# A change to a kernel

A Trainium2 kernel in raw Bass. Each change is traced through the code before it is run; then its result is given, and at the end why.

## The inputs

From the reference program:

~~~python
D_MODEL = 1024
BATCH = 1
SEQ = 512
DEPTH = 2
D_ATTN = 512
ATTN_HEADS = 4
ATTN_QK_DIM = 64
ATTN_V_DIM = 128
Q_BLOCK = 128
REL_BUCKETS = 32
REL_MAX_DISTANCE = 128
SUBLN_EPS = 1e-5
D_HYENA = 512
HYENA_ORDER = 2
HYENA_SHORT_CONV = 3
N_DIRS = 2
FILTER_BANDS = 16
FILTER_EMB = 2 * FILTER_BANDS + 1
FILTER_WIDTH = 64
FAST_DECAY_PCT = 0.3
SLOW_DECAY_PCT = 1.5
DECAY_TARGET = 1e-2
NORM_EPS = 1e-6
FILTER_CH = N_DIRS * HYENA_ORDER * D_HYENA
W_IN_COLS = 4 * D_ATTN + 4 * D_HYENA + 2 * D_MODEL
GDN_HEADS = 4
GDN_DK = 128
GDN_DV = 128
GDN_CHUNK = 64
CONV_K = 4
MLA_HEADS = 8
MLA_Q_LORA = 384
MLA_KV_LORA = 256
MLA_NOPE = 128
MLA_ROPE = 64
MLA_DV = 128
ROPE_THETA = 10000.0
LRU_WIDTH = 512
LRU_BLOCKS = 8
LRU_BW = LRU_WIDTH // LRU_BLOCKS
RG_C = 8.0
RMS_EPS = 1e-6
L2_EPS = 1e-6
GDN_WIDTH = GDN_HEADS * GDN_DV
MLA_WIDTH = MLA_HEADS * MLA_DV
MIX_WIDTH = GDN_WIDTH + MLA_WIDTH + LRU_WIDTH
MLA_QK = MLA_NOPE + MLA_ROPE
IN_WIDTH = sum(IN_SPLITS)
def setup_inputs(seed=0):
    out = dict(first_inputs(seed))
    for name, value in second_inputs(seed + 1).items():
        if name != "x":
            out[name + "_2"] = value
    return out
def setup_inputs(seed=0):
    import zlib
    import numpy as np
    out = dict(_drawn_inputs(seed))
    spreads = {}
    factors = {'conv_b': 6.359,
     'flt_b1': 3.507,
     'flt_b2': 2.712,
     'flt_freq': 8.0,
     'norm_gain_2': 8.0,
     'gdn_out_norm_2': 8.0,
     'mla_q_norm_2': 8.0,
     'mla_kv_norm_2': 8.0,
     'lru_conv_b_2': 4.9,
     'lru_b_r_2': 27.911,
     'lru_b_i_2': 8.0,
     'final_norm_2': 26.775}
    for name, (base, spread) in spreads.items():
        noise = np.random.default_rng([zlib.crc32(name.encode()), seed]).standard_normal(out[name].shape)
        drawn = base * np.exp(spread * noise) if base else spread * noise
        out[name] = __import__('jax').numpy.asarray(drawn.astype(out[name].dtype))
    for name, factor in factors.items():
        out[name] = (out[name] * factor).astype(out[name].dtype)
    return out
~~~

## The kernel

This version passes the check below. Parts that the changes do not touch are left out, as marked.

~~~python
import math
from contextlib import ExitStack
import numpy as np
import concourse.bass as bass
from concourse import mybir
ALU = mybir.AluOpType
ACT = mybir.ActivationFunctionType
AX = mybir.AxisListType
F32 = mybir.dt.float32
F32R = mybir.dt.float32r
P = 128
S = 512
D = 1024
KT = D // P
NT = S // P
DEPTH = 2
NCONST = 5
H = 4
# ... lines 19 to 22 left out
BUCKETS = 32
# ... lines 24 to 32 left out
ROPE = 64
GATES = 32 + H
PAIR = 32 + H
# ... lines 36 to 47 left out
PARTS = {"A0": 0, "M0": 1, "A1": 2, "M1": 3, "B0": 4, "V0": 5, "B1": 6, "V1": 7}
LATE_PARTS = {"M0": 0, "M1": 1, "V0": 2, "V1": 3}
def columns(parts):
    at, n = {}, 0
    for name, k in parts:
        at[name] = n
        n += k
    return at, n
COL_A, NCOL_A = columns([("pre", 8), ("post", 8), ("subln", 1), ("cw", 36), ("cb", 12), ("fb", 8)])
COL_B, NCOL_B = columns([("norm", 8), ("gw", 48), ("gout", 1), ("qn", 3), ("kvn", 2), ("lw", 16), ("lb", 4),
                         ("br", 4), ("bi", 4), ("ap", 4), ("fin", 8)])
CON, NCON = columns([("ident", P), ("incl", P), ("lvl", len(LEVELS) * P), ("neg", P), ("cos", S), ("sin", S),
# ... lines 60 to 71 left out
    BESIDE_LATENT[NT * _h] = [("mz", _h - 1)]
for _h, _n in enumerate((10, 18, 22, 26)):
# ... lines 74 to 86 stand in the diff
            turn, tbs = FILTERS_AFTER.get(j, (0, ()))
            jobs += [("flt", l, turn, tb, d) for tb in tbs for d in range(DIRS)]
# ... lines 89 to 103 left out
            jobs += [("wt", l, h, i)] + ([("o", l, h - 1)] if i == 0 and h else [])
        jobs += [("ga", l, 0), ("o", l, H - 1)]
# ... lines 106 to 114 stand in the diff
        jobs += [("lb", l, j) for j in range(8)] + [("gN", l)]
        jobs += [("gB", l, h, 1) for h in range(H)] + [("mkv", l, 0)]
# ... lines 117 to 130 left out
        for n, (h, i) in enumerate(todo):
            jobs += ([("ms", l, h, i), ("ms", l, *todo[1])] if n == 0 else [])
            jobs += ([("ms", l, *todo[n + 2])] if n + 2 < len(todo) else [])
            jobs += [(g, l, j) for g, j in BESIDE_LATENT[n]]
# ... lines 135 to 141 stand in the diff
    for job in psum_plan():
        g, l, n = job[0], job[1], job[-1]
        if g == "wo2":
            split += [("wo2a", l, m) for m in {0: (0, 1), 1: ()}.get(n, (n,))]
# ... lines 146 to 150 left out
def load_order():
    at = {job: n for n, job in enumerate(psum_plan())}
# ... lines 153 to 158 left out
    for l in range(DEPTH):
        todo += [(at["flt", l, 0, 3, 1] + 0.3, "filter weights", l), (at["u", l, 9] + 0.3, "park", l),
                 (at["iy", l, 0, 3] + 0.3, "unpark", l),
                 (at["iy", l, 1, 3] + 0.3, "bias", l), (at["os", l, H - 1] + 0.3, "x in", f"A{l}"),
                 (at["ps", l] + 0.3, "x out", f"A{l}"), (at["mo", l, MH - 1] + 0.4, "x in", f"B{l}")]
        if l:
            todo += [(at["os", l - 1, H - 1] + 0.4, "layer", l), (at["wo2", l - 1, KT - 1] + 0.3, "x out", f"B{l - 1}")]
    todo += [(at["ps", DEPTH - 1] + 0.2, "gate blocks", 0), (at["mo", 0, MH - 1] + 0.3, "gate blocks", 1)]
    return [what for _, *what in sorted(todo)]
# ... lines 168 to 174 stand in the diff
    "mlp_arg": (DEPTH, 3), "mlp_sb": (DEPTH, 3), "decay": (DEPTH, ORDERS, 4), "pq1": (DEPTH, ORDERS, 4),
    "hg": (DEPTH, ORDERS), "yeo": (DEPTH, ORDERS, 4), "z_out": (DEPTH, ORDERS, 4), "zh_used": (DEPTH, 4),
    "ga_sig": (DEPTH, 2), "gh_sig": (DEPTH, 2), "gated": (DEPTH, KT), "post_sq": (DEPTH, KT),
# ... lines 178 to 187 left out
def program(nc, t):
    ctx = ExitStack()
    with ctx:
        def sb(name, shape):
            return ctx.enter_context(nc.sbuf_tensor(name, shape, F32))
        def sem(name):
            return ctx.enter_context(nc.semaphore(name))
        h_hi = sb("h_hi", [P, KT, S])
        h_lo = sb("h_lo", [P, KT, S])
# ... lines 197 to 199 left out
        wdir = sb("wdir", [P, 2, CHUNK])
        con = sb("con", [P, NCON])
        colA = sb("colA", [P, DEPTH, NCOL_A])
        colB = sb("colB", [P, DEPTH, NCOL_B])
        ones = sb("ones", [P, P])
        onecol = sb("onecol", [P, 2 * H])
# ... lines 206 to 211 stand in the diff
        heads4 = sb("heads4", [H, DEPTH, 2])
        sel = sb("sel", [PAIR, H * P])
        relb = sb("relb", [2 * BUCKETS, H])
        banks = [ctx.enter_context(nc.psum_tensor(f"bank{i}", [P, 512], F32)) for i in range(8)]
        ARENA = 31360
        with nc.sbuf_tensor("arena", [P, ARENA], F32) as arena:
            pass
        def region(plan):
            at, n = {}, 0
# ... lines 221 to 232 left out
        HYENA = 16640
# ... lines 234 to 254 left out
        PH = arena[:, ra["uc"] + 2048:ra["uc"] + 6144].rearrange("p (k s) -> p k s", k=KT)
# ... lines 256 to 293 left out
        xs = {"A0": tiles8(HYENA), "A1": tiles8(HYENA), "B0": tiles8(HYENA), "B1": tiles8(rb["q"]), "F": tiles8(rb["q"])}
        hs = {"A0": tiles8(HYENA + KT * S), "B1": tiles8(rb["q"] + KT * S)}
# ... lines 296 to 303 left out
        onehot = parts_at[0:2 * BUCKETS, 0:1024]
        relw = parts_at[0:2 * BUCKETS, 1024:1536].rearrange("p (h n) -> p h n", h=H)
# ... lines 306 to 308 left out
        rows = typed("rows", rb["spare"], 3 * S)[0:PAIR, :].rearrange("p (n s) -> p n s", n=3)
# ... lines 310 to 312 left out
        ident = con[:, CON["ident"]:CON["ident"] + P]
# ... lines 314 to 316 left out
        sinT = con[:, CON["sin"]:CON["sin"] + S]
        def lvl(n):
# ... lines 319 to 324 stand in the diff
        bank_full = [sem(f"bank_full{n}") for n in range(8)]
        bank_read = [sem(f"bank_read{n}") for n in range(8)]
        PLACE = {job: (n % 8, n // 8 + 1) for n, job in enumerate(psum_plan())}
# ... lines 328 to 330 left out
        x_first = [sem(f"x_first{half}") for half in range(2)]
        x_in, x_out = sem("x_in"), sem("x_out")
# ... lines 333 to 349 left out
        def up(name, *index):
            raised[name] += 1
            assert raised[name] == count(name, *index), (name, index)
            return steps[name]
        def after(name, *index):
            return steps[name], count(name, *index)
        def bank(*job):
            return banks[PLACE[job][0]]
        def filled(*job):
            return bank_full[PLACE[job][0]]
        def full(*job):
            return bank_full[PLACE[job][0]], PLACE[job][1]
        def release(*job):
            return bank_read[PLACE[job][0]]
        def read(*job):
            return bank_read[PLACE[job][0]], PLACE[job][1]
# ... lines 366 to 446 left out
        def _(pe):
            mm = nc.tensor.matmul
            order = iter(psum_plan())
            def take(*job):
                assert next(order) == job, job
                n, turn = PLACE[job]
                if turn > 1:
                    pe.wait_ge(bank_read[n], turn - 1)
                return banks[n]
# ... lines 456 to 460 left out
            def split_tile(*job, parts=None, ps=None):
# ... lines 462 to 477 left out
                for k in range(KT):
                    if parts:
                        pe.wait_ge(*after("h_lo_odd" if k % 2 else "h_lo", LATE_PARTS[parts], k // 2))
# ... lines 481 to 487 left out
                ins.then_inc(filled(*job), 1)
            def split_pair(first, second, parts):
# ... lines 490 to 494 left out
                for k in range(KT):
                    pe.wait_ge(*after("h_hi", PARTS[parts], k))
                    for ps, hi, lo, job in pair_:
                        mm(ps[:, 0:S], hi[:, k, :].bitcast(F32R), h_hi[:, k, :].bitcast(F32R), start=k == 0, stop=False)
                        mm(ps[:, 0:S], lo[:, k, :].bitcast(F32R), h_hi[:, k, :].bitcast(F32R), start=False, stop=False)
                for ps, hi, lo, job in pair_:
                    for k in range(KT):
                        pe.wait_ge(*after("h_rest", parts, k))
# ... lines 503 to 508 stand in the diff
                    pe.wait_ge(*after(*wait))
# ... lines 510 to 529 stand in the diff
                        pe.wait_ge(layer_in, 16 * 5 * (l + 1))
                        pe.wait_ge(ztab_in, 16 * (l + 1))
                        mm(ps[0:FW, 0:S], mlpw[0:EMB, 0:FW], ztab, start=True, stop=True).then_inc(filled("mlp", l, n), 1)
                    else:
                        pe.wait_ge(*after("mlp_sb", l, n - 1))
                        span_ = FW * (DIRS if n == 2 else 1)
                        mm(ps[0:span_, 0:S], mlpw[:, n * FW:n * FW + span_], aT[0:FW, :], start=True, stop=True).then_inc(filled("mlp", l, n), 1)
                def filters(o, tb):
                    for d in range(DIRS):
                        ps = take("flt", l, o, tb, d)
                        rows_ = slice(FW * d, FW * d + FW)
                        mm(ps[:, 0:512], aT[rows_, tb:S:RES],
                           fwo[rows_, :], start=True, stop=True).then_inc(filled("flt", l, o, tb, d), 1)
                def tile(g, j):
# ... lines 544 to 546 left out
                    per, kt, src = {"pa": (2, 4, za), "ph": (2, 4, uc)}[g]
# ... lines 548 to 551 left out
                    ins.then_inc(filled(g, l, j), 1)
# ... lines 553 to 655 left out
                for h in range(H):
                    for j in BEFORE_HEAD_NORM[h]:
                        tile("ga", j)
                    column_sums(("os", l, h), [(tmp[:, h % 2, :], ("o_sq", l, h))])
                for j in BEFORE_HEAD_NORM[H]:
                    tile("ga", j)
                pe.wait_ge(*after("ya", l, H - 1))
                for j in range(KT):
# ... lines 664 to 674 stand in the diff
                        return
                    per, kt, src = {"qn": (2, 3, cq), "qr": (2, 3, cq), "kn": (2, 2, ckv)}[g]
                    ps = take(g, l, j)
                    w = direct_w((g, l, j - j % per), kt)
                    for k in range(kt):
                        ins = mm(ps[:, 0:S], w[:, j % per, k, :], src[:, k, :], start=k == 0, stop=k == kt - 1)
                    ins.then_inc(filled(g, l, j), 1)
# ... lines 682 to 684 left out
                def values_tile(h):
# ... lines 686 to 691 left out
                    ins.then_inc(filled("vv", l, h), 1)
                def row_sums(job, srcs, waits):
                    ps = take(*job)
                    for n, src in enumerate(srcs):
                        pe.wait_ge(*after(*waits[n]))
# ... lines 697 to 700 left out
                    split_tile("lx", l, j)
                for j in range(4):
                    tile("gc", j)
# ... lines 704 to 713 left out
                    tile("gc", j)
                tile("gba")
                for j in range(8, 12):
                    tile("gc", j)
# ... lines 718 to 895 left out
                own = [(oc_hi[:, j, :], oc_rest[:, j, :], ("oc_hi", l, j), ("oc_rest", l, j)) for j in range(4)] + \
# ... lines 897 to 916 left out
                split_tile("wo2", l, 0, parts=f"V{l}", ps=begun[0])
# ... lines 918 to 924 stand in the diff
            steps_done = [0]
            def link(ins):
                steps_done[0] += 1
                ins.then_inc(act_step, 1)
                act.wait_ge(act_step, steps_done[0])
            act.dma_start(onehot_raw, t["onehot"]).then_inc(bias_in, 16)
            act.dma_start(relb[:, :], t["rel_bias"]).then_inc(bias_in, 16)
            def split_weights(n):
                act.wait_ge(raw_in[n % 2], 16 * (n // 2 + 1))
                f = KT * width(split[n])
                a(w_hi[:, n % 2, 0:f].bitcast(F32R), wraw[:, n % 2, 0:f], ACT.Copy).then_inc(hi_done, 1)
# ... lines 936 to 947 left out
            def parts_hi(ph, src, wait):
                for k in range(KT):
                    if ph[0] == "V" and k == 4:
                        follow_half(int(ph[1]), 0)
                    act.wait_ge(*wait(k))
                    a(h_hi[:, k, :].bitcast(F32R), src[:, k, :], ACT.Copy).then_inc(up("h_hi", PARTS[ph], k), 1)
            def load_roots():
                link(a(small[:, 60:61], small[:, 4:5], ACT.Sqrt))
            def squares(ph, x_done):
                if ph in ("B1", "F"):
                    load_roots()
                for k in range(KT):
# ... lines 960 to 992 stand in the diff
                    dst = {"q": qA, "k": kA, "v": vA, "gh": PH, "ga": PA}[g]
                    await_split(g, l, j)
                    a(dst[:, j, :], bank(g, l, j)[:, 0:S], ACT.Copy, scale=0.125 if g == "q" else 1.0).then_inc(release(g, l, j), 1)
                    act.wait_ge(*read(g, l, j))
                def conv_mid(j):
                    await_split("u", l, j)
                    a(uc[:, j, :], bank("u", l, j)[:, 0:S], ACT.Identity, scale=ca("cw", 12 + j),
                      bias=ca("cb", j)).then_inc(up("uc_mid", l, j), 1)
                act.wait_ge(*after("mlp_arg", l, 0))
                a(aT[0:FW, :], aT[0:FW, :], ACT.Sin).then_inc(up("mlp_sb", l, 0), 1)
                def decays(turn, tbs):
# ... lines 1004 to 1006 left out
                    for tb in tbs:
# ... lines 1008 to 1011 left out
                        a(fls[tb % 2][:, 0:2, :], delta, ACT.Exp,
                          scale=con[:, CON["t"] + tb:CON["t"] + tb + 1]).then_inc(up("decay", l, turn, tb), 1)
# ... lines 1014 to 1088 left out
                def exps(h, i):
                    for cc in range(2):
                        act.wait_ge(*after("lmax", l, h, i, cc))
                        a(LG[:, i % 2, cc, :], LG[:, i % 2, cc, :], ACT.Exp,
                                   bias=small[:, 20 + 2 * (i % 2) + cc:21 + 2 * (i % 2) + cc],
# ... lines 1094 to 1107 left out
                for n, (h, i) in enumerate(todo):
# ... lines 1109 to 1116 left out
                    if n == KT - 1:
                        for half in range(2):
                            gates_ = PH[:, 4 * half:4 * half + 4, :]
                            a(gates_, gates_, ACT.Sigmoid).then_inc(up("gh_sig", l, half), 1)
                keep("ga", 0)
                keep_values(H - 1)
                for h in range(H):
                    for sq in ((0, 1), (2,), (3,), ())[h]:
                        if sq >= 2:
                            act.wait_ge(*full("os", l, sq - 2))
                        a(tmp[:, sq % 2, :], oA[:, sq, :], ACT.Square).then_inc(up("o_sq", l, sq), 1)
                        act.wait_ge(*after("o_sq", l, sq))
# ... lines 1129 to 1135 left out
                for half in range(2):
                    gates_ = PA[:, 4 * half:4 * half + 4, :]
                    a(gates_, gates_, ACT.Sigmoid).then_inc(up("ga_sig", l, half), 1)
                parts_hi(f"M{l}", PA, lambda k: after("gated", l, k))
                for j in range(KT):
                    if j == KT - 1:
                        load_roots()
# ... lines 1143 to 1160 stand in the diff
                        await_split(*job)
                    else:
                        act.wait_ge(*full(*job))
                    a(dst, bank(*job)[:, 0:S], ACT.Copy).then_inc(release(*job), 1)
                    act.wait_ge(*read(*job))
                def conv_mid(j):
                    await_split("gc", l, j)
                    a(gqkv(j), bank("gc", l, j)[:, 0:S], ACT.Identity, scale=cb("gw", 36 + j),
                      bias=ZERO).then_inc(up("gc_mid", l, j), 1)
                def row_root(job, dst, n):
                    act.wait_ge(*full(*job))
                    a(dst, bank(*job)[0:H, 0:S], ACT.Sqrt, scale=1.0 / n, bias=EPS6[0:H, :]).then_inc(release(*job), 1)
# ... lines 1173 to 1182 left out
                for j in range(4):
                    await_split("lx", l, j)
                    a(lu[:, j, :], bank("lx", l, j)[:, 0:S], ACT.Identity, scale=cb("lw", 12 + j),
                               bias=cb("lb", j)).then_inc(up("lx_mid", l, j), 1)
# ... lines 1187 to 1258 left out
                for j in range(5):
                    dst, src = (cqs[:, j, :], cq[:, j, :]) if j < 3 else (l2sq[:, j - 3, :], ckv[:, j - 3, :])
# ... lines 1261 to 1299 left out
                def turned_hi(h):
                    own = slice(ROPE * (h % 2), ROPE * (h % 2) + ROPE)
# ... lines 1302 to 1319 left out
                def mexps(h, i):
# ... lines 1321 to 1323 left out
                    a(pm[:, m, 0:n], bank("ms", l, h, i)[:, 0:n], ACT.Exp, scale=msc,
                               bias=small[:, 20 + m:21 + m], accum_out=small[:, 24 + m:25 + m]).then_inc(release("ms", l, h, i), 1)
# ... lines 1326 to 1338 left out
                for n, (h, i) in enumerate(todo):
# ... lines 1340 to 1346 left out
                    if 8 <= n < 12:
                        act.wait_ge(*after("qr_lo", l, MH - 1))
                        a(oc_hi[:, n - 8, :].bitcast(F32R), oc[:, n - 8, :], ACT.Copy).then_inc(up("oc_hi", l, n - 8), 1)
# ... lines 1350 to 1353 left out
                for h in range(4):
                    act.wait_ge(*after("mixed", l, h))
                    a(oa_hi[:, h, :].bitcast(F32R), oa[:, h, :], ACT.Copy).then_inc(up("oa_hi", l, h), 1)
                keep_values(MH - 1)
                keep(("mz", l, MH - 1), zm[:, MH - 1, :])
# ... lines 1359 to 1365 stand in the diff
            steps_done = [0]
            def link(ins):
                steps_done[0] += 1
                ins.then_inc(dve_step, 1)
                dve.wait_ge(dve_step, steps_done[0])
# ... lines 1371 to 1375 left out
            v.memset(zeros, 0.0).then_inc(up("ones",), 1)
            dve.wait_ge(*after("ones",))
            dve.wait_ge(bias_in, 32)
            link(v.tensor_copy(onehot[0:BUCKETS, :].bitcast(F32R), onehot_raw))
            v.tensor_copy(onehot[BUCKETS:2 * BUCKETS, :].bitcast(F32R), onehot_raw).then_inc(up("onehot"), 1)
            for h in range(H):
                link(v.tensor_scalar(relw[:, h, :].bitcast(F32R), zeros, relb[:, h:h + 1], None, ALU.add))
                rest = relw[BUCKETS:2 * BUCKETS, h, :]
# ... lines 1384 to 1389 stand in the diff
                for k in range(1, KT, 2):
                    dve.wait_ge(*after("h_hi", PARTS[ph], k))
                    v.tensor_tensor(h_lo[:, k, :].bitcast(F32R), src[:, k, :], h_hi[:, k, :],
                                    ALU.subtract).then_inc(up("h_lo_odd", LATE_PARTS[ph], k // 2), 1)
            def add_squares(tiles, which, squares, done, l):
                for k in which:
# ... lines 1396 to 1419 stand in the diff
                                                    ALU.mult, ALU.add, small[:, 10 + n:11 + n]).then_inc(up("lam_sums", l, n), 1)
# ... lines 1421 to 1572 left out
                for n, (h, i) in enumerate(todo):
# ... lines 1574 to 1576 left out
                    if n >= KT:
# ... lines 1578 to 1580 left out
                        v.tensor_tensor(PH[:, j, :], bank("ph", l, j)[:, 0:S], PH[:, j, :], ALU.mult).then_inc(release("ph", l, j), 1)
# ... lines 1582 to 1589 left out
                for j in range(KT):
                    dve.wait_ge(*full("pa", l, j))
                    dve.wait_ge(*after("ga_sig", l, j // 4))
                    v.tensor_tensor(PA[:, j, :], bank("pa", l, j)[:, 0:S], PA[:, j, :], ALU.mult).then_inc(release("pa", l, j), 1)
                    dve.wait_ge(*read("pa", l, j))
# ... lines 1595 to 1611 stand in the diff
                link(v.tensor_tensor(s, s, y, ALU.mult))
# ... lines 1613 to 1616 left out
                link(v.scalar_tensor_tensor(acc, acc, 1.0, s, ALU.add, ALU.mult))
                link(v.tensor_scalar(acc, acc, 2.0, None, ALU.mult))
# ... lines 1619 to 1625 stand in the diff
                    for tap in (2, 1, 0):
                        lag = 3 - tap
                        ins = v.scalar_tensor_tensor(lu[:, j, lag:S], ps[:, 0:S - lag], cb("lw", 4 * tap + j),
                                                        lu[:, j, lag:S], ALU.mult, ALU.add)
                        if tap == 0:
                            ins.then_inc(release("lx", l, j), 1)
                            dve.wait_ge(*read("lx", l, j))
                        else:
                            link(ins)
                def conv(j):
                    dve.wait_ge(*after("gc_mid", l, j))
                    ps = bank("gc", l, j)
                    for tap in (2, 1, 0):
# ... lines 1639 to 1641 left out
                        if tap == 0:
                            ins.then_inc(release("gc", l, j), 1)
                            dve.wait_ge(*read("gc", l, j))
# ... lines 1645 to 1837 left out
                def turned_lo(h):
                    own = slice(ROPE * (h % 2), ROPE * (h % 2) + ROPE)
                    other = slice(ROPE * (1 - h % 2), ROPE * (1 - h % 2) + ROPE)
# ... lines 1841 to 1879 left out
                for n, (h, i) in enumerate(todo):
# ... lines 1881 to 1883 left out
                    if 10 <= n < 14:
                        dve.wait_ge(*after("oc_hi", l, n - 10))
                        v.tensor_tensor(oc_rest[:, n - 10, :].bitcast(F32R), oc[:, n - 10, :], oc_hi[:, n - 10, :],
                                        ALU.subtract).then_inc(up("oc_rest", l, n - 10), 1)
# ... lines 1888 to 1895 left out
                for j in range(4):
                    dve.wait_ge(*after("oa_hi", l, j))
                    v.tensor_tensor(oa_rest[:, j, :].bitcast(F32R), oa[:, j, :], oa_hi[:, j, :],
                                    ALU.subtract).then_inc(up("oa_rest", l, j), 1)
# ... lines 1900 to 1904 left out
                dve.wait_ge(x_in, 16 * (DEPTH + l + 1))
                for k in range(KT):
                    dve.wait_ge(*full("wo2", l, k))
# ... lines 1908 to 1915 stand in the diff
            starts = {}
            for l in range(DEPTH):
                for ph, src, job in ((f"M{l}", PA, ("wo", l, 0)), (f"V{l}", ob, ("wo2a", l, 0))):
                    starts[SPLIT_AT[job] + 2] = ph, src
# ... lines 1920 to 1925 left out
            def add_odd(l):
                for k in range(1, KT, 2):
                    pool.wait_ge(*after("post", l, k))
                    nc.gpsimd.tensor_tensor(xs["A0"][:, k, :], xs["A0"][:, k, :], PH[:, k, :],
                                            ALU.add).then_inc(up("x_odd", l, k // 2), 1)
            for n in range(len(split)):
# ... lines 1932 to 1936 left out
                if n in starts:
                    ph, src = starts[n]
# ... lines 1939 to 1972 left out
        for part, m in enumerate((np.cos(th), -np.sin(th))):
# ... lines 1974 to 1993 left out
def kernel(**inputs):
# ... lines 1995 to 1997 left out
    def cols(a):
# ... lines 1999 to 2016 left out
    whole.update(pa=x["w_pa"], ph=x["w_ph"], wo=x["w_out"], qn=uq[..., :P].reshape(DEPTH, QL, -1),
                 qr=uq[..., P:].reshape(DEPTH, QL, -1), kn=ukv[..., :P].reshape(DEPTH, KVL, -1),
                 vv=ukv[..., P:].reshape(DEPTH, KVL, -1))
    whole["wo2"] = np.concatenate([x["w_out_2"][:, 1536:], x["w_out_2"][:, :1536]], 1)
    def chunk(g, l, n, tiles=1, rows=slice(None)):
# ... lines 2022 to 2026 left out
    w_split = np.stack([chunk("wo2" if job[0] == "wo2a" else job[0], job[1], job[2] if len(job) > 2 else 0,
                              rows=halves.get(job[0], slice(None))) for job in split])
# ... lines 2029 to 2034 left out
    sel = np.zeros((PAIR, H * P), np.float32)
# ... lines 2036 to 2063 left out
    rows = nc.dram_tensor("bias_rows", (H, P, 1024), F32).ap()
# ... lines 2065 to 2069 left out
~~~

## The check

Each version is built for the chip and then run in the instruction-level simulator with its race detector on. The run must end, and the outputs must be finite and agree with the reference within bounds. A version can fail by a data race, a semaphore race, a deadlock, NaN or inf, wrong values, a read of memory that it has not written, or a refusal by the build. The simulator fills memory that was never written with NaN and refuses most reads of bytes that still belong to an earlier tile.

## Change 1, to the kernel above

~~~diff
--- before.py
+++ after.py
@@ -74,13 +74,15 @@
     BESIDE_LATENT[_n] = [("gz", _h)]
 BESIDE_STATE = [[("kn", n)] if n < 4 else [("vv", n - 4)] for n in range(NC_)]
 TURN_AT = {1: "vN", 2: "kN"}
+RS_AT = 6
+SUMMED = {"A0": 0, "B1": 1, "F": 2}
 BEFORE_HEAD_NORM = [(1,), (2,), (3, 4), (5,), (6, 7)]
 def psum_plan():
-    jobs = [("ss", "A0")] + [("bias", h, half) for h in range(H) for half in range(2)]
+    rows = [("bias", h, half) for h in range(H) for half in range(2)]
+    jobs = [("ss", "A0")] + rows[:RS_AT] + [("rs", "A0")] + rows[RS_AT:]
     def transform(kind, l, o):
         return [(kind, l, o, n) for n in range(8)]
     for l in range(DEPTH):
-        jobs += [("ss", f"A{l}")] if l else []
         for j in range(12):
             jobs += [("mlp", l, j // 2)] if j in (0, 2, 4) else []
             jobs += [("u", l, j)]
@@ -106,9 +108,10 @@
         for h in range(H):
             jobs += [("ga", l, j) for j in BEFORE_HEAD_NORM[h]] + [("os", l, h)]
         jobs += [("ga", l, j) for j in BEFORE_HEAD_NORM[H]]
-        jobs += [(g, l, j) for g in ("pa", "wo") for j in range(KT)] + [("ps", l)]
+        jobs += [(g, l, j) for g in ("pa", "wo") for j in range(KT)] + [("ps", l), ("r", l), ("rs", f"A{l + 1}" if l + 1 < DEPTH else "B0")]
     for l in range(DEPTH):
-        jobs += [("ss", f"B{l}")] + [("lx", l, j) for j in range(4)] + [("gc", l, j) for j in range(4)]
+        jobs += [("ss", "B1"), ("rs", "B1")] if l else []
+        jobs += [("lx", l, j) for j in range(4)] + [("gc", l, j) for j in range(4)]
         jobs += [("lg", l, j, gate) for j in range(4) for gate in range(2)]
         jobs += [("gc", l, j) for j in range(4, 8)] + [("gba", l)] + [("gc", l, j) for j in range(8, 12)]
         jobs += [("lz", l, j) for j in range(4)] + [("l2", l, 0), ("mq", l, 0), ("l2", l, 1), ("mq", l, 1), ("mq", l, 2)]
@@ -135,7 +138,7 @@
             jobs += [("mt", l, h, i)] + ([("mo", l, h - 1)] if i == 0 and h else [])
         jobs += [("mo", l, MH - 1)]
         jobs += [("mz", l, MH - 1)] + [("wo2", l, j) for j in range(KT)]
-    return jobs + [("ss", "F")]
+    return jobs + [("ss", "F"), ("rs", "F")]
 def weight_chunks():
     split, direct = [], []
     per = {"pa": 2, "ph": 2, "qr": 2, "qn": 2, "kn": 2, "vv": 2}
@@ -168,7 +171,8 @@
 NORMS = {"A0": 0, "A1": 1, "B0": 2, "B1": 3, "F": 4}
 LV = len(LEVELS)
 STEPS = {
-    "post_acc": (DEPTH,), "sq_acc": (DEPTH,), "ones": (), "sel": (), "gc_rows": (DEPTH,), "beta_rows": (DEPTH,), "relb": (H,), "onehot": (), "sq": (5, KT), "h": (5, KT), "h_hi": (8, KT), "h_lo": (4, KT // 2), "h_lo_odd": (4, KT // 2), "h_rest": (4, KT),
+    "post_acc": (DEPTH, KT - 1), "wo_x": (DEPTH, KT), "post_root": (DEPTH,), "post_inv": (DEPTH,), "norm_sum": (DEPTH,),
+    "norm_root": (5,), "norm_inv": (5,), "gains": (), "sq_acc": (DEPTH,), "ones": (), "sel": (), "gc_rows": (DEPTH,), "beta_rows": (DEPTH,), "relb": (H,), "onehot": (), "sq": (3, KT), "h": (5, KT), "h_hi": (8, KT), "h_lo": (4, KT // 2), "h_lo_odd": (4, KT // 2), "h_rest": (4, KT),
     "post": (DEPTH, KT), "x": (DEPTH, KT // 2), "x_odd": (DEPTH, KT // 2),
     "lam_sums": (DEPTH, 2), "lam_exp": (DEPTH,), "uc_mid": (DEPTH, 12),
     "lmax": (DEPTH, H, NT, 2), "exp": (DEPTH, H, NT, 2), "w": (DEPTH, H, NT), "o_sq": (DEPTH, H), "ya": (DEPTH, H),
@@ -206,6 +210,7 @@
         rs = sb("rs", [P, S])
         tmp = sb("tmp", [P, 2, S])
         small = sb("small", [P, 64])
+        cols = sb("cols", [P, 40])
         lamv = sb("lamv", [P, 4, 64])
         mlpw = sb("mlpw", [FW, 2 * FW + DIRS * FW])
         mlpc = sb("mlpc", [DIRS * FW, 4])
@@ -319,6 +324,10 @@
             return con[:, CON["lvl"] + n * P:CON["lvl"] + (n + 1) * P]
         def bh(a, n=H):
             return a.unsqueeze(1).broadcast_to([P, n, P])
+        r_col, rs_col, ss_col, e_col = (cols[:, 4 * n:4 * n + 4] for n in range(4))
+        gain2 = cols[:, 16:32].rearrange("p (l k) -> p l k", l=DEPTH)
+        last2 = cols[:, 32:36].rearrange("p (l n) -> p l n", l=DEPTH)
+        sums = hs["A0"]
         EPS6, EPS5, ZERO, EPSL, ONE = (small[:, n:n + 1] for n in range(5))
         steps = {name: sem(name) for name in STEPS}
         act_step, dve_step = sem("act_step"), sem("dve_step")
@@ -503,6 +512,22 @@
                         ins = mm(ps[:, 0:S], hi[:, k, :].bitcast(F32R), h_lo[:, k, :].bitcast(F32R), start=False,
                                  stop=k == KT - 1)
                     ins.then_inc(filled(*job), 1)
+            def token_sums(job, tiles):
+                ps = take(*job)
+                for n, (src, other, at, waits) in enumerate(tiles):
+                    for wait in waits:
+                        pe.wait_ge(*after(*wait))
+                    wide_ = other.shape[-1]
+                    for tt in range(NT):
+                        ins = mm(ps[:, 4 * tt + at:4 * tt + at + wide_], src[:, tt * P:(tt + 1) * P], other,
+                                 start=n == 0 and tt == 0, stop=n == len(tiles) - 1 and tt == NT - 1)
+                ins.then_inc(filled(*job), 1)
+            def spread(job, col, *wait):
+                ps = take(*job)
+                pe.wait_ge(*after(*wait))
+                for tt in range(NT):
+                    ins = mm(ps[:, tt * P:(tt + 1) * P], col[:, tt:tt + 1].broadcast_to([P, P]), ident, start=True, stop=True)
+                ins.then_inc(filled(*job), 1)
             def column_sums(job, tiles):
                 ps = take(*job)
                 for n, (src, wait) in enumerate(tiles):
@@ -510,20 +535,22 @@
                     ins = mm(ps[:, 0:S], ones[:, :], src, start=n == 0, stop=n == len(tiles) - 1)
                 ins.then_inc(filled(*job), 1)
             pe.wait_ge(*after("ones"))
-            column_sums(("ss", "A0"), [(hs["A0"][:, k, :], ("sq", "A0", k)) for k in range(KT)])
+            token_sums(("ss", "A0"), [(hs["A0"][:, k, :], ones[:, 0:1], 0, [("sq", 0, k)]) for k in range(KT)])
             pe.wait_ge(*after("onehot"))
-            for h in range(H):
+            def bias_row(n):
+                h, half = n // 2, n % 2
+                ps = take("bias", h, half)
                 pe.wait_ge(*after("relb", h))
-                for half in range(2):
-                    job = ("bias", h, half)
-                    ps = take(*job)
-                    mm(ps[:, :], relw[:, h, :].bitcast(F32R), onehot[:, half * 512:half * 512 + 512].bitcast(F32R),
-                       start=True, stop=True).then_inc(filled(*job), 1)
+                mm(ps[:, :], relw[:, h, :].bitcast(F32R), onehot[:, half * 512:half * 512 + 512].bitcast(F32R),
+                   start=True, stop=True).then_inc(filled("bias", h, half), 1)
+            for n in range(RS_AT):
+                bias_row(n)
             pe.wait_ge(const_in, 16 * NCONST)
+            spread(("rs", "A0"), rs_col, "norm_inv", "A0")
+            for n in range(RS_AT, 2 * H):
+                bias_row(n)
             for l in range(DEPTH):
                 ph = f"A{l}"
-                if l:
-                    column_sums(("ss", ph), [(hs[ph][:, k, :], ("sq", ph, k)) for k in range(KT)])
                 def network(n):
                     ps = take("mlp", l, n)
                     if n == 0:
@@ -664,11 +691,21 @@
                     tile("pa", j)
                 for j in range(KT):
                     split_tile("wo", l, j, parts=None if j else f"M{l}")
-                column_sums(("ps", l), [(hs["A0"][:, 0, :], ("post_acc", l))])
+                one = ones[:, 0:1]
+                if l == 0:
+                    pe.wait_ge(*after("gains"))
+                token_sums(("ps", l), [(sums[:, 0, :], one, 0, [("post_acc", l, KT - 2)]), (sums[:, 1, :], one, 1, []),
+                                       (sums[:, 6, :], one, 2, []), (sums[:, 3, :], last2[:, l, :], 0, [("post_sq", l, KT - 1)]),
+                                       (sums[:, 5, :], one, 2, [("wo_x", l, KT - 1)])])
+                spread(("r", l), r_col, "post_inv", l)
+                to = f"A{l + 1}" if l + 1 < DEPTH else "B0"
+                spread(("rs", to), rs_col, "norm_inv", to)
             for l in range(DEPTH):
                 ph = f"B{l}"
-                column_sums(("ss", ph), [(hs[ph][:, k, :], ("sq", ph, k)) for k in range(KT)] if l == 0 else
-                            [(hs[ph][:, 0, :], ("sq_acc", 0))])
+                if l:
+                    token_sums(("ss", ph), [(hs[ph][:, 0, :], ones[:, 0:1], 0, [("sq_acc", 0)]),
+                                            (hs[ph][:, KT - 1, :], ones[:, 0:1], 0, [("sq", 1, KT - 1)])])
+                    spread(("rs", ph), rs_col, "norm_inv", ph)
                 def tile(g, j=None):
                     if g in SPLIT:
                         split_tile(*((g, l) if j is None else (g, l, j)))
@@ -918,7 +955,9 @@
                 split_tile("wo2", l, 1, ps=begun[1])
                 for j in range(2, KT):
                     split_tile("wo2", l, j, ps=own_half(j))
-            column_sums(("ss", "F"), [(hs["F"][:, 0, :], ("sq_acc", 1))])
+            token_sums(("ss", "F"), [(hs["F"][:, 0, :], ones[:, 0:1], 0, [("sq_acc", 1)]),
+                                     (hs["F"][:, KT - 1, :], ones[:, 0:1], 0, [("sq", 2, KT - 1)])])
+            spread(("rs", "F"), rs_col, "norm_inv", "F")
         @block.scalar
         def _(act):
             a = nc.scalar.activation
@@ -960,33 +999,34 @@
                     if ph in ("B1", "F"):
                         await_split("wo2", NORMS[ph] - 3, k)
                     act.wait_ge(*x_done(k))
-                    a(hs[ph][:, k, :], xs[ph][:, k, :], ACT.Square).then_inc(up("sq", ph, k), 1)
-                    act.wait_ge(*after("sq", ph, k))
+                    a(hs[ph][:, k, :], xs[ph][:, k, :], ACT.Square).then_inc(up("sq", SUMMED[ph], k), 1)
+                    act.wait_ge(*after("sq", SUMMED[ph], k))
             def root(job, n, eps, dst=rs[:, :]):
                 act.wait_ge(*full(*job))
                 a(dst, bank(*job)[:, 0:S], ACT.Sqrt, scale=1.0 / n, bias=eps).then_inc(release(*job), 1)
                 act.wait_ge(*read(*job))
+            def token_root(ph):
+                act.wait_ge(*full("ss", ph))
+                a(rs_col, bank("ss", ph)[:, 0:16].rearrange("p (t n) -> p t n", n=4)[:, :, 0], ACT.Sqrt, scale=1.0 / D,
+                  bias=EPS6).then_inc(up("norm_root", ph), 1)
             act.wait_ge(*after("ones"))
             load_roots()
             squares("A0", lambda k: (x_first[k // 4], 16))
             split_weights(0)
             split_weights(1)
-            root(("ss", "A0"), D, EPS6)
+            token_root("A0")
             def keep_bias(which):
                 for n in which:
                     h, half = n // 2, n % 2
                     act.wait_ge(*full("bias", h, half))
                     a(wide[:, h, half * 512:half * 512 + 512], bank("bias", h, half)[:, :], ACT.Copy).then_inc(release("bias", h, half), 1)
-            keep_bias(range(3))
+            keep_bias(range(4))
             for l in range(DEPTH):
                 ph = f"A{l}"
                 ca = lambda name, n=0: colA[:, l, COL_A[name] + n:COL_A[name] + n + 1]
-                if l:
-                    squares(ph, lambda k: after("x_odd" if k % 2 else "x", l - 1, k // 2))
-                    root(("ss", ph), D, EPS6)
                 parts_hi(ph, hs[ph], lambda k: after("h", ph, k))
                 if l == 0:
-                    keep_bias(range(3, 2 * H))
+                    keep_bias(range(4, 2 * H))
                     act.wait_ge(const_in, 16 * NCONST)
                     a(sel[:, :].bitcast(F32R), sel_raw, ACT.Copy).then_inc(up("sel"), 1)
                 def keep(g, j):
@@ -1143,18 +1183,26 @@
                         act.wait_ge(*full("wo", l, j))
                     else:
                         await_split("wo", l, j)
-                    a(hs["A0"][:, j, :], bank("wo", l, j)[:, 0:S], ACT.Square).then_inc(up("post_sq", l, j), 1)
+                    if j >= 3:
+                        act.wait_ge(*after("post_acc", l, j - 2))
+                    a(sums[:, 2 + j % 2 if j else 0, :], bank("wo", l, j)[:, 0:S], ACT.Square).then_inc(up("post_sq", l, j), 1)
                     if j == KT - 1:
                         await_split("wo", l, j)
-                    a(PH[:, j, :], bank("wo", l, j)[:, 0:S], ACT.Copy).then_inc(release("wo", l, j), 1)
+                    act.wait_ge(*after("wo_x", l, j))
+                    a(PH[:, j, :], bank("wo", l, j)[:, 0:S], ACT.Copy, scale=ca("post", j)).then_inc(release("wo", l, j), 1)
                     act.wait_ge(*read("wo", l, j))
-                root(("ps", l), D, EPS6)
+                act.wait_ge(*full("ps", l))
+                a(r_col, bank("ps", l)[:, 0:16].rearrange("p (t n) -> p t n", n=4)[:, :, 0], ACT.Sqrt, scale=1.0 / D,
+                  bias=EPS6).then_inc(up("post_root", l), 1)
+                to = f"A{l + 1}" if l + 1 < DEPTH else "B0"
+                act.wait_ge(*after("norm_sum", l))
+                a(rs_col, ss_col, ACT.Sqrt, scale=1.0 / D, bias=EPS6).then_inc(up("norm_root", to), 1)
             for l in range(DEPTH):
                 ph = f"B{l}"
                 cb = lambda name, n=0: colB[:, l, COL_B[name] + n:COL_B[name] + n + 1]
-                squares(ph, lambda k: read("wo2", l - 1, k) if l else
-                        after("x_odd" if k % 2 else "x", DEPTH - 1, k // 2))
-                root(("ss", ph), D, EPS6)
+                if l:
+                    squares(ph, lambda k: read("wo2", l - 1, k))
+                    token_root(ph)
                 parts_hi(ph, hs[ph], lambda k: after("h", ph, k))
                 def keep(job, dst):
                     if job[0] in SPLIT:
@@ -1359,7 +1407,7 @@
                 a(zm[:, 4:8, :], zm[:, 4:8, :], ACT.Silu).then_inc(up("z_silu", l, 2), 1)
                 parts_hi(f"V{l}", ob, lambda k: after("mixed", l, 4 + k))
             squares("F", lambda k: read("wo2", DEPTH - 1, k))
-            root(("ss", "F"), D, EPS6)
+            token_root("F")
         @block.vector
         def _(dve):
             v = nc.vector
@@ -1384,6 +1432,10 @@
                 v.tensor_scalar(rest.bitcast(F32R), rest, relb[BUCKETS:2 * BUCKETS, h:h + 1], -1.0, ALU.subtract,
                                 ALU.mult).then_inc(up("relb", h), 1)
             dve.wait_ge(const_in, 16 * NCONST)
+            post_ = colA[:, :, COL_A["post"]:COL_A["post"] + KT]
+            link(v.tensor_tensor(gain2, post_, post_, ALU.mult))
+            link(v.memset(last2[:, :, 0:1], 1.0))
+            v.tensor_copy(last2[:, :, 1:2], gain2[:, :, KT - 1:KT]).then_inc(up("gains"), 1)
             def recip():
                 link(v.reciprocal(rs[:, :], rs[:, :]))
             def lo_odd(ph, src):
@@ -1396,24 +1448,39 @@
                     dve.wait_ge(*after(*squares, k))
                     if k:
                         ins = v.tensor_tensor(tiles[:, 0, :], tiles[:, 0, :], tiles[:, k, :], ALU.add)
-                        if k == KT - 1:
+                        if k == KT - 2:
                             ins.then_inc(up(done, l), 1)
                         else:
                             link(ins)
+            def invert_root(ph):
+                dve.wait_ge(*after("norm_root", ph))
+                if ph == "A0":
+                    v.tensor_copy(ss_col, bank("ss", ph)[:, 0:16].rearrange("p (t n) -> p t n", n=4)[:, :, 0]).then_inc(release("ss", ph), 1)
+                elif ph in SUMMED:
+                    v.sem_inc(release("ss", ph), 1)
+                v.reciprocal(rs_col, rs_col).then_inc(up("norm_inv", ph), 1)
+            def normed(ph, k, gain):
+                if k == 0:
+                    dve.wait_ge(*full("rs", ph))
+                ins = v.scalar_tensor_tensor(hs[ph][:, k, :], xs[ph][:, k, :], gain(k), bank("rs", ph)[:, 0:S], ALU.mult, ALU.mult)
+                ins.then_inc(up("h", ph, k), 1)
+            def rests(ph):
+                dve.wait_ge(*after("h", ph, KT - 1))
+                v.sem_inc(release("rs", ph), 1)
+                for k in range(KT):
+                    dve.wait_ge(*after("h_hi", PARTS[ph], k))
+                    v.tensor_tensor(h_lo[:, k, :].bitcast(F32R), hs[ph][:, k, :], h_hi[:, k, :],
+                                    ALU.subtract).then_inc(up("h_rest", ph, k), 1)
             def norm_in(ph, gain):
-                dve.wait_ge(*read("ss", ph))
-                recip()
+                invert_root(ph)
                 for k in range(KT):
-                    v.scalar_tensor_tensor(hs[ph][:, k, :], xs[ph][:, k, :], gain(k), rs[:, :], ALU.mult, ALU.mult).then_inc(up("h", ph, k), 1)
-                if ph != "F":
-                    for k in range(KT):
-                        dve.wait_ge(*after("h_hi", PARTS[ph], k))
-                        v.tensor_tensor(h_lo[:, k, :].bitcast(F32R), hs[ph][:, k, :], h_hi[:, k, :],
-                                        ALU.subtract).then_inc(up("h_rest", ph, k), 1)
+                    normed(ph, k, gain)
             for l in range(DEPTH):
                 ph = f"A{l}"
                 ca = lambda name, n=0: colA[:, l, COL_A[name] + n:COL_A[name] + n + 1]
-                norm_in(ph, lambda k: ca("pre", k))
+                if l == 0:
+                    norm_in(ph, lambda k: ca("pre", k))
+                rests(ph)
                 dve.wait_ge(layer_in, 16 * 5 * (l + 1))
                 for n in range(2):
                     v.tensor_tensor_reduce(tmp[:, n, 0:64], lamv[:, 2 * n, :], lamv[:, 2 * n + 1, :], 1.0, 0.0,
@@ -1595,17 +1662,62 @@
                     dve.wait_ge(*read("ph", l, j))
                     v.tensor_tensor(PA[:, j, :], PA[:, j, :], PH[:, j, :], ALU.add).then_inc(up("gated", l, j), 1)
                 lo_odd(f"M{l}", PA)
-                add_squares(hs["A0"], range(KT), ("post_sq", l), "post_acc", l)
+                dve.wait_ge(x_in, 16 * (l + 1))
+                for j in range(KT):
+                    dve.wait_ge(*full("wo", l, j))
+                    dve.wait_ge(*after("post_sq", l, j))
+                    own = {0: 6, KT - 1: 5}.get(j, 4)
+                    v.scalar_tensor_tensor(sums[:, own, :], bank("wo", l, j)[:, 0:S], ca("post", j), xs["A0"][:, j, :],
+                                           ALU.mult, ALU.mult).then_inc(up("wo_x", l, j), 1)
+                    if j == KT - 1:
+                        break
+                    if j == 0:
+                        v.tensor_scalar(sums[:, 1, :], sums[:, 0, :], gain2[:, l, 0:1], None, ALU.mult).then_inc(up("post_acc", l, j), 1)
+                    else:
+                        sq = sums[:, 2 + j % 2, :]
+                        dve.wait_ge(*after("wo_x", l, j))
+                        link(v.tensor_tensor(sums[:, 6, :], sums[:, 6, :], sums[:, 4, :], ALU.add))
+                        link(v.tensor_tensor(sums[:, 0, :], sums[:, 0, :], sq, ALU.add))
+                        v.scalar_tensor_tensor(sums[:, 1, :], sq, gain2[:, l, j:j + 1], sums[:, 1, :], ALU.mult,
+                                               ALU.add).then_inc(up("post_acc", l, j), 1)
+                    dve.wait_ge(*after("post_acc", l, j))
+                to = f"A{l + 1}" if l + 1 < DEPTH else "B0"
+                gain = (lambda k: colA[:, l + 1, COL_A["pre"] + k:COL_A["pre"] + k + 1]) if l + 1 < DEPTH else \
+                       (lambda k: colB[:, 0, COL_B["norm"] + k:COL_B["norm"] + k + 1])
+                dve.wait_ge(*after("post_root", l))
+                v.reciprocal(r_col, r_col).then_inc(up("post_inv", l), 1)
+                dve.wait_ge(*after("post_inv", l))
+                part = bank("ps", l)[:, 0:16].rearrange("p (t n) -> p t n", n=4)
+                link(v.tensor_tensor(e_col, part[:, :, 1], r_col, ALU.mult))
+                v.scalar_tensor_tensor(e_col, part[:, :, 2], 2.0, e_col, ALU.mult, ALU.add).then_inc(release("ps", l), 1)
                 dve.wait_ge(*read("ps", l))
-                recip()
-                dve.wait_ge(x_in, 16 * (l + 1))
-                for k in range(KT):
-                    v.scalar_tensor_tensor(PH[:, k, :], PH[:, k, :], ca("post", k), rs[:, :], ALU.mult,
-                                           ALU.mult).then_inc(up("post", l, k), 1)
-                    if k % 2:
-                        dve.wait_ge(*after("post", l, k - 1))
-                        v.tensor_tensor(xs["A0"][:, k - 1, :], xs["A0"][:, k - 1, :], PH[:, k - 1, :],
-                                        ALU.add).then_inc(up("x", l, k // 2), 1)
+                link(v.tensor_tensor(e_col, e_col, r_col, ALU.mult))
+                link(v.tensor_tensor(ss_col, ss_col, e_col, ALU.add))
+                v.tensor_scalar(ss_col, ss_col, 0.0, None, ALU.max).then_inc(up("norm_sum", l), 1)
+                def scaled(k):
+                    v.tensor_tensor(PH[:, k, :], PH[:, k, :], bank("r", l)[:, 0:S], ALU.mult).then_inc(up("post", l, k), 1)
+                    if k == KT - 1:
+                        dve.wait_ge(*after("post", l, k))
+                        v.sem_inc(release("r", l), 1)
+                def joined(k):
+                    dve.wait_ge(*after("post", l, k))
+                    v.tensor_tensor(xs["A0"][:, k, :], xs["A0"][:, k, :], PH[:, k, :], ALU.add).then_inc(up("x", l, k // 2), 1)
+                def next_h(k):
+                    dve.wait_ge(*after("x_odd" if k % 2 else "x", l, k // 2))
+                    normed(to, k, gain)
+                invert_root(to)
+                dve.wait_ge(*full("r", l))
+                scaled(0)
+                scaled(1)
+                for k in range(0, KT, 2):
+                    joined(k)
+                    if k + 2 < KT:
+                        scaled(k + 2)
+                        scaled(k + 3)
+                    if k:
+                        next_h(k - 1)
+                    next_h(k)
+                next_h(KT - 1)
             def log1p_of(y, s, s2, acc):
                 link(v.tensor_scalar(s, y, 2.0, None, ALU.add))
                 link(v.reciprocal(s, s))
@@ -1619,7 +1731,9 @@
             for l in range(DEPTH):
                 ph = f"B{l}"
                 cb = lambda name, n=0: colB[:, l, COL_B[name] + n:COL_B[name] + n + 1]
-                norm_in(ph, lambda k: cb("norm", k))
+                if l:
+                    norm_in(ph, lambda k: cb("norm", k))
+                rests(ph)
                 for j in range(4):
                     dve.wait_ge(*after("lx_mid", l, j))
                     ps = bank("lx", l, j)
@@ -1908,8 +2022,7 @@
                     v.tensor_tensor(xs["F"][:, k, :], xs["F"][:, k, :], bank("wo2", l, k)[:, 0:S], ALU.add).then_inc(release("wo2", l, k), 1)
                     dve.wait_ge(*read("wo2", l, k))
                     if k:
-                        add_squares(hs["F"], (k - 1,), ("sq", "F" if l else "B1"), "sq_acc", l)
-                add_squares(hs["F"], (KT - 1,), ("sq", "F" if l else "B1"), "sq_acc", l)
+                        add_squares(hs["F"], (k - 1,), ("sq", 1 + l), "sq_acc", l)
             norm_in("F", lambda k: colB[:, 0, COL_B["fin"] + k:COL_B["fin"] + k + 1])
         @block.gpsimd
         def _(pool):
~~~

### Trace

1. Hunks in order.
   - `RS_AT`, `SUMMED`, `psum_plan`: "ss" jobs for A1/B0 go; "rs" jobs and "r" come in, so banks shift.
   - `STEPS`: seven new semaphores; `sq` becomes (3, KT), `post_acc` (DEPTH, KT-1).
   - `cols` [P, 40]; views `r_col`, `rs_col`, `ss_col`, `e_col`, `gain2`, `last2`; `sums = hs["A0"]`.
   - PE: `token_sums`, `spread`, `bias_row`, new "ps" operands.
   - ACT: `token_root`, `keep_bias` split at 4, the "wo" loop, square roots on [P, 4].
   - DVE: `gains`, `invert_root`, `normed`, `rests`, the "wo" loop, the interleaved `scaled`/`joined`/`next_h`.
   - `add_squares` stops at tile KT-2.

2. Plan against PE order at the start. Plan: ss (bank 0), bias 0..5 (banks 1..6), rs (7), bias 6 (bank 0 turn 2), bias 7 (bank 1 turn 2), mlp (2), u0 (3), u1 (4), mlp (5). PE issues the same order. Bias 6 needs `bank_read[0]` at 1: `v.tensor_copy(ss_col, ...)` raises it. Bias 7 needs bias 0 released, and mlp, u0 and u1 need bias 1..3; `keep_bias(range(4))` does all four before `parts_hi`. Bank 5 needs bias 4, kept after `parts_hi`, which depends only on rs. Could ACT block first? `token_root` needs ss; DVE then needs `norm_root`. No cycle.

3. `token_sums` values. out = src.T @ other puts 128 tokens on partitions at column 4*tt+at. Only n=0, tt=0 has start. The Trainium skill's PSUM page says this clears the bits over the whole bank and written quadrants, so tt=1..3 and the other columns overwrite on first write and then add. "ps": column 0 gets sums 0 plus tile 3 times 1; column 1 gets sums 1 plus tile 3 times `gain2`; column 2 gets sums 6 plus sums 5. The unwritten column 3 is never selected by the readers. Sound.

4. `spread`: stationary `col` broadcast, moving `ident`, gives out[m, n] = col[n]. Four starts hit one bank, each clearing bits, but no column accumulates, so data stays. `ident` comes after `pe.wait_ge(const_in, ...)`.

5. New columns: indices 0:16, 16:32 and 32:36 are disjoint in 40. `gain2` is linked, the memset is linked, and the copy raises `gains` after const_in; PE waits `gains` at l=0. Growth is 160 bytes per partition.

6. The "wo" loop, by hand.
   - j=0: ACT squares into sums 0; DVE waits `post_sq`, writes sums 6 and raises `wo_x`; sums 1 = sums 0 * gain.
   - j=1: square into sums 3; product into sums 4; DVE waits `wo_x` at 2 before adding 4 to 6, then linked adds, then `post_acc` 1.
   - j=3: ACT waits `post_acc` 1 before rewriting sums 3.
   - j=6: square in sums 2, after `post_acc` 4.
   - j=7: square in sums 3 after `post_acc` 5, product in sums 5, then break; `post_acc` was raised 7 times, matching KT-1.
   Can ACT and DVE meet in one bank? Square, then DVE after `post_sq`, then Copy after `wo_x`: strictly serial, and Copy holds the release. Each DVE op has at most one PSUM input.

7. Could waiting for `x_in` earlier stall the chain? DVE now waits before wo 0, and the bank releases depend on it. The load is queued at `("os", l, H-1) + 0.3`, ahead of pa and wo. Its own waits are in omitted lines; nothing printed makes it depend on wo.

8. Does early use of sums 1, 3, 4 and 6 hit live data? The old code wrote all eight tiles of `hs["A0"]` during the same loop, the first as soon as wo 0 was full. By then PE's pa reads and DVE's `lo_odd` have been issued earlier in order, and wo 0 needs those parts. The arena map is omitted; the printed lines show no remaining reader.

9. After "ps". ACT reads the bank, raises `post_root`; DVE waits for it, inverts `r_col`, then reads part. e = (part1*r + 2*part2)*r and ss += e, which is the expansion of sum((x + r*g*w)^2). Every dependent step has a link, the `post_inv` wait, or `read("ps")`. Then `norm_sum`, ACT root, `norm_root`, reciprocal, `norm_inv`, spread. ACT waits only for DVE work that needs no later ACT work, so this does not lock.

10. Is PH complete when `scaled(0)` reads it? ACT waits `read("wo", l, j)` for each j before the "ps" root, and DVE waited `post_root`. `scaled` order is 0,1,2,3,...,7, matching `post` counts. k=0: joined(0), scaled 2 and 3, next_h(0). k=2: joined(2), scaled 4 and 5, next_h(1) after `x_odd` 0, next_h(2). k=6: joined(6), next_h(5), next_h(6), then next_h(7) after `x_odd` 3. Pool's `add_odd` needs only `post`. The old ACT squares needed the same `x_odd`, and now ACT reaches it through `h`. Its place in Pool's loop is omitted.

11. `v.sem_inc` is the shape the PSUM page warns about, since a sequencer increment does not wait for earlier engine work. Each use: `release("r")` follows a wait on `post` 7; `release("rs")` follows a wait on `h` KT-1; `release("ss")` in B1/F follows `norm_root`, raised by the only bank reader. The counts are reached only when all earlier reads finished. Closed.

12. Does `next_h` overwrite tiles still read by PE? The sums tiles are read only by the "ps" job, complete before `post_root`. Overlap of `hs[to]` with PH: the old squares wrote tile k after the same `x`/`x_odd`, so `next_h(k)` starts no earlier relative to those reads.

13. Squares in B1/F: DVE adds tile k-1 for k=1..7, so tiles 0..6; `sq_acc` fires at tile 6 = KT-2; PE adds tile 7 after `sq` (1 or 2, 7). Indices 0, 1, 2 fit `sq` (3, KT). `norm_root` and `norm_inv` are raised A0, A1, B0, B1, F, matching NORMS order.

14. Later banks: ps, r and rs follow wo 0..7, taking the banks of wo 0, 1 and 2, all released by the Copies. `rests` frees rs before waiting on `h_hi`, and r is freed after `scaled(7)`; the next layer's PE work cannot block either.

15. Legality: ACT Copy with a [P, 1] scale is the one new operand form; the Trainium skill's ScalarE page gives scale as an immediate or a [128,1] pointer. GpSimd touches no PSUM.

16. Weighing: no fault follows from the printed lines. The riskiest access is DVE's read of a wo bank between two ACT reads, closed by `act.wait_ge(*after("wo_x", l, j))`. Residual risk lies in omitted arena and load-order lines. The forecast is a pass.

Verdict before the run: it passes the check (chance of passing: 77 in 100).

### Result

The version passed the check. It also gave the right result on a Trainium2 chip.

## Why change 1 passed

A near version failed with a data race:

~~~text
PsumBankConflict: PSUM bank conflict (core 0): Activation READ(bank1) and the earlier DVE READ(bank1) both use PSUM bank 1, partitions 0-31, and nothing orders them: the earlier instruction is DVE instruction #436 and engine Activation is only synchronized with DVE instructions through #435.
[cut]
~~~

From that version to this one:

~~~diff
--- before.py
+++ after.py
@@ -1666,4 +1666,5 @@
                 for j in range(KT):
                     dve.wait_ge(*full("wo", l, j))
+                    dve.wait_ge(*after("post_sq", l, j))
                     own = {0: 6, KT - 1: 5}.get(j, 4)
                     v.scalar_tensor_tensor(sums[:, own, :], bank("wo", l, j)[:, 0:S], ca("post", j), xs["A0"][:, j, :],
@@ -1671,5 +1672,4 @@
                     if j == KT - 1:
                         break
-                    dve.wait_ge(*after("post_sq", l, j))
                     if j == 0:
                         v.tensor_scalar(sums[:, 1, :], sums[:, 0, :], gain2[:, l, 0:1], None, ALU.mult).then_inc(up("post_acc", l, j), 1)
~~~

The weakest place is the "wo" bank, now read by two engines in one turn. ACT reads it twice, for the `Square` into `sums` and for the `Copy` into `PH`. DVE reads it in between, for the product with `xs["A0"]`. The rule comes from the skill's PSUM page: two engines must not access one bank and quadrant at once, reads against reads included. The message enforces the same rule.

Two waits make the three reads serial. `dve.wait_ge(*after("post_sq", l, j))` stands before DVE's `scalar_tensor_tensor`, so `Square` has finished. `act.wait_ge(*after("wo_x", l, j))` stands before `Copy`, so the product has finished.

The near version has the first wait only after the product. There, `Square` follows `full` or `await_split` and, from `j >= 3`, `post_acc` of trip `j - 2`, while the product follows `full("wo", l, j)`; none of these waits orders the two reads of one trip. At `j == KT - 1` the `break` skips the wait altogether. Its message names an Activation READ of bank1 unordered with an earlier DVE READ, DVE #436, with Activation synchronized only through #435. The pair is likely that product against `Square`, since `Copy` still waits for `wo_x`; the message names no source line. Moving the wait above the product removes the conflict. The passing version was also right on a chip; the near version on a chip: not run.

The trace in hindsight. Step 6 decided it: "Square, then DVE after post_sq, then Copy after wo_x: strictly serial" is the real protection. Step 16 picked the right access but credited only the `wo_x` wait, which guards `Copy`; the near run shows the `post_sq` wait is the other half.

Step 15 is false: "the one new operand form". The diff also adds `col[:, tt:tt + 1].broadcast_to([P, P])` as a stationary operand and `[P, 4]` reads of PSUM with step 4 through `[:, :, 0]`; the pass shows that the build and simulator took them.

Steps 7, 8, 10 and 12 rested partly on left-out lines (load waits, arena map, Pool's loop). The result settles those doubts for this version.

To carry over. When a change gives a second engine a read of a PSUM bank that another engine reads more than once, check a wait on each side of the new read, in every trip including one that ends in `break`; being full orders neither reader against the other.
